# A change to a kernel

A Trainium2 kernel in raw Bass. Each change is traced through the code before it is run; then its result is given, and at the end why.

## The inputs

From the reference program:

~~~python
D_MODEL = 1024
BATCH = 1
SEQ = 256
DEPTH = 1
DEC_BATCH = 8
DEC_SEQ = 8
PAST_LEN = 2048
PAGE_SIZE = 128
S5_WIDTH = D_MODEL // 2
S5_GROUP = 16
S5_NGROUPS = S5_WIDTH // S5_GROUP
S5_STATE = 64
RWKV_WIDTH = D_MODEL - S5_WIDTH
RWKV_HEAD = 64
RWKV_HEADS = RWKV_WIDTH // RWKV_HEAD
RWKV_IN = 4 * RWKV_WIDTH
IN_WIDTH = S5_WIDTH + RWKV_IN
MIX_WIDTH = S5_WIDTH + RWKV_WIDTH
LORA_DECAY = 64
LORA_AAA = 64
LORA_GATE = 128
DECAY_SCALE = 0.6065306597
N_MEM = 256
MEM_HEADS = 4
MEM_HEAD_DIM = D_MODEL // MEM_HEADS
MEM_SCALE = MEM_HEAD_DIM ** -0.5
N_EXPERTS = 32
TOP_K = 4
D_FF = D_MODEL
SWIGLU_LIMIT = 7.0
SWIGLU_ALPHA = 1.702
MOE_BLOCK = 128
RMS_EPS = 1e-5
GN_EPS = 64e-5
kernel_name = "hymba_s5_rwkv7_memxattn_moe_step"
~~~

## The kernel

This version passes the check below. Parts that the changes do not touch are left out, as marked.

~~~python
from contextlib import ExitStack
import numpy as np
import concourse.bass as bass
from concourse import mybir
F32 = mybir.dt.float32
U32 = mybir.dt.uint32
I32 = mybir.dt.int32
ALU = mybir.AluOpType
ACT = mybir.ActivationFunctionType
AX = mybir.AxisListType
P = 128
D = 1024
KT = D // P
TP, NB, TS = 256, 8, 8
T = TP + NB * TS
NM = 256
W5 = 512
CT = W5 // P
GC, NS = 16, 64
BL = 8
NBL = T // BL
PBL = TP // BL
PAIRS = 4
HN = 64
# ... lines 25 to 28 left out
NE, TOPK, FF = 32, 4, 1024
CAP = 64
PASSES = T // CAP
TT = 3
SCALE = MD ** -0.5
LIMIT, ALPHA = 7.0, 1.702
DECAY = 0.6065306597
RMS_EPS, GN_EPS = 1e-5, 64e-5
TWO_PI_HI, TWO_PI_LO = 6.28125, float(2 * np.pi - 6.28125)
ROUND = 12582912.0
VEC = {}
for _name, _n in (("norm_mix_g", 8), ("norm_ca_g", 8), ("norm_mem_g", 8), ("norm_ffn_g", 8), ("s5_d", 4), ("s5_glu_b", 4),
                  ("rwkv_mu", 24), ("rwkv_w0", 4), ("rwkv_a0", 4), ("rwkv_k_k", 4), ("rwkv_k_a", 4), ("rwkv_r_k", 4),
                  ("rwkv_ln_w", 4), ("rwkv_ln_b", 4), ("prev", 128)):
    VEC[_name] = (sum(n for _, n in VEC.values()), _n)
NVEC = sum(n for _, n in VEC.values())
CON = {}
for _name, _n in (("ident", 128), ("headones", 128), ("ones", 128), ("level", 6 * 64), ("strict", 128), ("incl", 128),
                  ("seqmask", 8), ("carry", T), ("window", T), ("iota", 128), ("earlier", 128), ("sign", 1),
                  ("ident64", 64), ("onerow", 64)):
    CON[_name] = (sum(n for _, n in CON.values()), _n)
# ... lines 50 to 58 left out
CHUNK = 2048
# ... lines 60 to 65 left out
FIRST = {k: PRE.index(k) for k in dict.fromkeys(PRE)}
# ... lines 67 to 74 left out
SLOT, EXPERT_SLOT = _slots()
# ... lines 76 to 79 left out
class Regions:
    def __init__(self, at):
        self.at = at
    def take(self, n):
        self.at += n
        return self.at - n
# ... lines 86 to 91 left out
XT, VECO, CONO, SMWO = (_keep.take(n) for n in (KT * T, NVEC, NCON, NSMW))
MK, MV, MEMT = (_keep.take(2048) for _ in range(3))
WORK = _keep.at
_w = Regions(WORK)
N1, UWIN, FO, EO, S5O, PWO, UT = (_w.take(n) for n in (KT * T, 8 * T, 1024, 1024, NS5P, 448, CT * (T + 7)))
X0T, YL, KKO, MIX, PEND, SHIFT = (_w.take(n) for n in (T, T, 256, KT * T, 48, 144))
RW += [N1 + ROW * i for i in range(8)]
CAO = RW[10]
TOTAL = 53200
_w = Regions(WORK)
NT, QT, PROB, SPROB, PT, SPT, OT = (_w.take(n) for n in (KT * T, KT * T, 2048, 512, 2048, 512, KT * T))
# ... lines 103 to 114 stand in the diff
IN_ORDER = "kzrv"
MIX_ORDER = ([("load", 0), ("load", 1), ("f", 0), ("memnorm", 0)] + _tiles("in", "k", 0, 4) + [("win", 0), ("par", 0), ("c", 0)] + _tiles("in", "z", 0, 2)
             + [("f", 1), ("blk", 0), ("y", 0), ("win", 1)] + _tiles("in", "z", 2, 4)
# ... lines 118 to 147 left out
FILLERS = ["mk6", "mk7"] + MEM_V
def job_names():
# ... lines 150 to 169 left out
    yield from [f"bo{i}" for i in TILES4]
    yield from rwkv_names()
    yield from FILLERS
    yield from [f"me{i}" for i in TILES4]
    yield from [f"va{i}" for i in TILES4]
    yield from [f"o{n}" for n in range(8)]
    yield from ["q0", "q1", "ss_c"] + [f"q{n}" for n in range(2, 8)]
    yield from [f"sp{h}" for h in range(MH)]
    yield from [f"sb{i}" for i in range(2)]
    yield from [f"tp{i}" for i in range(4)]
    yield "tb"
# ... lines 181 to 191 stand in the diff
          ("u_", 1), ("us", 0), ("sf", 0), ("", 0.5))
def _fill():
    units, at, due, fill = [(job, k) for job in FILLERS for k in range(KT)], 0, 0.0, {}
    for job in RWKV_JOBS:
        due += next(rate for prefix, rate in _RATES if job.startswith(prefix))
        n = len(units) if job == RWKV_JOBS[-1] else int(due)
        fill[job] = units[at:n]
        at = max(at, n)
# ... lines 200 to 202 left out
def _banks():
    job, uses, at = {}, [0] * 8, 0
    for name in job_names():
# ... lines 206 to 211 stand in the diff
            bank, at = at % 8, at + 1
        job[name] = (bank, uses[bank])
        uses[bank] += 1
    return job, uses
JOB, _uses = _banks()
BANK_USES = list(_uses)
# ... lines 218 to 222 left out
def build(nc, a, o):
    with ExitStack() as ctx:
        BIG = ctx.enter_context(nc.sbuf_tensor("big", [P, TOTAL], F32))
        ps = [ctx.enter_context(nc.psum_tensor(f"bank{i}", [P, 512], F32)) for i in range(8)]
        u_dram = nc.dram_tensor("u_windows", [W5, T + 7], F32)
        sems = {}
        def S(name):
            if name not in sems:
                sems[name] = ctx.enter_context(nc.semaphore(name))
            return sems[name]
        psum_full = [S(f"psum_full{i}") for i in range(8)]
        psum_free = [S(f"psum_free{i}") for i in range(8)]
        ring_full = [S(f"ring_full{i}") for i in range(SLOTS)]
        def view(at, *shape, lo=0, hi=P):
            n = int(np.prod(shape))
            v = BIG[lo:hi, at:at + n]
            names = "abcd"[:len(shape)]
            if len(shape) == 1:
                return v
            return v.rearrange(f"p ({' '.join(names)}) -> p {' '.join(names)}", **dict(zip(names, shape)))
        def con(name, lo=0, hi=P):
            at, n = CON[name]
            return BIG[lo:hi, CONO + at:CONO + at + n]
        def vec(name, i=0):
            at, _ = VEC[name]
            return BIG[:, VECO + at + i:VECO + at + i + 1]
# ... lines 249 to 252 left out
        def over(ap, axis, n):
            v = ap.unsqueeze(axis)
            shape = list(v.shape)
            shape[axis] = n
            return v.to_broadcast(shape)
        class Steps:
            def __init__(self, eng, own):
                self.eng, self.own, self.count = eng, S(own), {}
            def __call__(self, ins, signal=None):
# ... lines 262 to 264 left out
                ins.then_inc(sem, 1)
                self.eng.wait_ge(sem, self.count[key])
            def read_out(self, ins, job):
                bank, n = JOB[job]
                ins.then_inc(psum_free[bank], 1)
                self.eng.wait_ge(psum_free[bank], n + 1)
        def computed(eng, job):
            bank, n = JOB[job]
            eng.wait_ge(psum_full[bank], n + 1)
            return ps[bank]
        def stored(eng, job):
            bank, n = JOB[job]
            eng.wait_ge(psum_free[bank], n + 1)
        xT, n1 = view(XT, KT, T), view(N1, KT, T)
# ... lines 279 to 303 left out
        shift = view(SHIFT, 4, CT, NB + 1)
# ... lines 305 to 316 left out
        def all_passes(eng, expert, next_pass=None):
# ... lines 318 to 320 left out
            with eng.Fori(1, PASSES) as p:
                with eng.If(most > p * CAP):
                    if next_pass:
                        next_pass(p)
                    with eng.Fori(0, NE) as e:
                        expert(p * NE + e, e)
        nT, qT, oT, rx2 = view(NT, KT, T), view(QT, KT, T), view(OT, KT, T), view(RX, T)
        prob, sprob = view(PROB, MH, 2, NM), view(SPROB, 2, NM)
# ... lines 329 to 342 stand in the diff
        idxf, g4, gsum = view(SCR + 336, TT, 8), view(SCR + 360, TT, 4), view(SCR + 372, TT)
# ... lines 344 to 349 stand in the diff
            sp.dma_start(xT, a["xT"]).then_inc(S("x_in"), 16)
            sp.dma_start(view(CONO, NCON), a["consts"]).then_inc(S("consts_in"), 16)
            sp.dma_start(view(VECO, NVEC), a["vecs"]).then_inc(S("vecs_in"), 16)
# ... lines 353 to 370 left out
            def expert_dst(j):
                at = EXPERT_SLOT[j] * CHUNK
                return view(at, CHUNK) if j < 8 else view(at, 2, D)
# ... lines 374 to 386 stand in the diff
                    if j == 7:
                        sp.wait_ge(psum_full[1], it + BANK_USES[1])
                    elif j == 11:
                        sp.wait_ge(psum_full[4], it * 2 + (BANK_USES[4] - 1))
# ... lines 391 to 394 left out
            with sp.Fori(1, NE) as e:
                load_expert(e, e)
            most = most_tokens(sp)
            with sp.Fori(1, PASSES) as p:
                with sp.If(most > p * CAP):
# ... lines 400 to 407 stand in the diff
            sp.wait_ge(S("s5_stored"), 16)
            sp.wait_ge(S("y_out"), 16 * TT)
        @block.tensor
        def _(pe):
            def start_job(job):
                for filler, k in FILL_AT.get(job, ()):
                    fill(filler, k)
                bank, n = JOB[job]
                if n:
                    pe.wait_ge(psum_free[bank], n)
                return ps[bank]
            def end_job(ins, job):
                ins.then_inc(psum_full[JOB[job][0]], 1)
# ... lines 421 to 437 left out
            ones, ident, headones = con("ones"), con("ident"), con("headones")
# ... lines 439 to 461 left out
            def s5_block(ct):
# ... lines 463 to 466 left out
                for q in range(PAIRS):
                    for g in range(2):
                        for ri, e in ((0, E_r), (1, E_i)):
                            at = (ri * PAIRS + q) * NBL
# ... lines 471 to 493 left out
            def fill(job, k):
                b = start_job(job) if k == 0 else ps[JOB[job][0]]
                if job.startswith("mk"):
                    n = int(job[2])
                    ins = mm(b[:, 0:NM], chunk(FIRST["memk"] + n // 2, 2, KT, P)[:, n % 2, k, :], memT[:, k, :],
                             start=(k == 0), stop=(k == KT - 1))
                else:
                    q, t = int(job[2]), int(job[3])
                    ins = mm(b[:, 0:256], memT[:, k, t * P:(t + 1) * P], chunk(FIRST["memv"] + q, KT, 256)[:, k, :],
# ... lines 503 to 728 left out
            for g in range(2):
                for half in range(2):
                    stored(pe, f"ob{g}{half}")
                    b = start_job(f"ox{g}{half}")
                    for n in range(4):
                        at = half * 512 + n * P
                        last = nc.tensor.transpose(b[:, n * P:(n + 1) * P], srow[:, g, at:at + P], ident)
                    end_job(last, f"ox{g}{half}")
            stored(pe, "ox11")
# ... lines 738 to 740 left out
            sums("ss_f", nT, T, ones)
            pe.wait_ge(S("x2g"), KT)
            b = start_job("lgt")
# ... lines 744 to 764 stand in the diff
                for s in range(t + 1):
                    last = mm(b[:, t * NE:(t + 1) * NE], con("earlier") if s == t else ones, mask[:, s, :], start=(s == 0), stop=(s == t))
            end_job(last, "pos")
            b = start_job("cnt")
            for s in range(TT):
                last = mm(b[:, 0:NE], ones, mask[:, s, :], start=(s == 0), stop=(s == TT - 1))
            end_job(last, "cnt")
            sides = [(0, slice(0, CAP)), (1, slice(CAP, 2 * CAP))]
            def gather():
                for t in range(TT):
                    for s, part in sides:
                        last = mm(ps[2][part, :], sel[:, t, :], htok[:, t, s * 512:s * 512 + 512], start=(t == 0), stop=(t == TT - 1))
                last.then_inc(psum_full[2], 1)
            def gathered():
                for k in range(4):
                    last = nc.tensor.transpose(ps[2][:, k * P:(k + 1) * P], hrow[:, k * P:(k + 1) * P], ident)
# ... lines 781 to 788 stand in the diff
            stored(pe, "th21")
# ... lines 790 to 801 stand in the diff
                    w = view(slot * CHUNK, CHUNK)
                    for bank in (0, 1):
                        for s, part in sides:
                            at = bank * FF + s * 512
                            last = mm(ps[bank][part, :], xte[:, k, :], w[:, at:at + 512], start=False, stop=(k == KT - 1))
                        if k == KT - 1:
# ... lines 808 to 818 stand in the diff
                pe.wait_ge(S("activated"), it + 1)
# ... lines 820 to 832 stand in the diff
                        pe.wait_ge(ring_full[slot], it * 16 + 16 * (USES[slot] + 1))
# ... lines 834 to 856 stand in the diff
            af = nc.scalar.activation
            act.wait_ge(S("x_in"), 16)
            for k in range(KT):
                step(af(xsq[:, k, :], xT[:, k, :], ACT.Square), "xsq")
            stored(act, "ss_x")
            step(af(view(YL, T), view(YL, T), ACT.Sqrt), "rx_sqrt")
            stored(act, "ss_m")
            step(af(view(KKO, NM), view(KKO, NM), ACT.Sqrt), "rm_sqrt")
            act.wait_ge(S("s5p_in"), 16)
            step(af(s5p("dt", 16), s5p("dt", 16), ACT.Exp), "s5_dt")
# ... lines 867 to 870 left out
            def copy(dst, job, src=None):
                b = computed(act, job)
                step.read_out(af(dst, b[:, 0:T] if src is None else src(b), ACT.Identity), job)
# ... lines 874 to 877 left out
            def s5_params(ct):
# ... lines 879 to 883 left out
                dst = view(KKO, PAIRS, 2, 32)
                step(af(dst[:, :, 0, 0:16], b[:, :, 0:16], ACT.Identity))
                step.read_out(af(dst[:, :, 1, 16:32], b[:, :, 16:32], ACT.Identity), f"kk{ct}")
            def load_windows(ct):
                if ct >= 2:
                    computed(act, f"loc{ct - 2}")
                for tap in range(BL):
                    src = bass.AP(u_dram, ct * P * (T + 7) + tap, [[T + 7, GC], [GC * (T + 7), 8], [1, T]])
                    act.dma_start(uwins[ct % 2][tap * GC:(tap + 1) * GC], src).then_inc(S(f"uwin_in{ct % 2}"), 16)
# ... lines 893 to 933 left out
            act.dma_start(o["s5"], s5fin).then_inc(S("s5_stored"), 16)
            act.wait_ge(S("shifts"), 4)
            act.dma_start(o["shift"], shift).then_inc(S("stores"), 16)
            reached = [0]
            def fillers(job=None):
                while reached[0] < len(RWKV_JOBS) and (job is None or reached[0] <= RWKV_JOBS.index(job)):
                    for f in FILL_DONE[RWKV_JOBS[reached[0]]]:
                        dst = mkT[:, int(f[2]), :] if f.startswith("mk") else mv[:, int(f[3]), int(f[2]) * 256:int(f[2]) * 256 + 256]
# ... lines 942 to 961 left out
            act.dma_start(o["wkv_p"], M[:, PC - 1]).then_inc(S("wkv_p_stored"), 16)
# ... lines 963 to 972 left out
            act.dma_start(o["wkv_s"], m0).then_inc(S("wkv_stored"), 16)
# ... lines 974 to 982 left out
            mx, sm = view(STAT, 16), view(STAT + 16, 16)
            for h in range(MH):
                act.wait_ge(S("neg_max"), h + 1)
                b = computed(act, f"sp{h}")
                for t in range(2):
                    i = 2 * h + t
                    ins = af(prob[:, h, t, :], b[:, t * NM:(t + 1) * NM], ACT.Exp, bias=mx[:, i:i + 1], scale=SCALE, accum_out=sm[:, i:i + 1])
# ... lines 990 to 1002 left out
            for g in range(2):
                for half in range(2):
                    b = computed(act, f"ox{g}{half}")[:, :].rearrange("p (n i r) -> p n i r", n=4, i=4)
                    for n in (0, 2):
                        h = (4 * half + n) // 2
                        dst = oT[:, 4 * half + n:4 * half + n + 2, TP + 32 * g:TP + 32 * g + 32].rearrange("p n (i t) -> p n i t", i=4)
                        ins = af(dst, b[:, n:n + 2, :, h * TS:(h + 1) * TS], ACT.Identity)
                        step.read_out(ins, f"ox{g}{half}") if n else step(ins)
            for n in range(KT):
                stored(act, f"co{n}")
                step(af(nT[:, n, :], xT[:, n, :], ACT.Square), "x2sq")
                step(af(hT[:, n, :], xT[:, n, :], ACT.Identity, scale=vec("norm_ffn_g", n)), "x2g")
            computed(act, "co7")
            act.dma_start(gfin, bass.AP(a["final_g"].tensor, 0, [[0, P], [1, D]])).then_inc(S("gfin_in"), 16)
            act.dma_start(rbias, bass.AP(a["router_b"].tensor, 0, [[0, P], [1, NE]])).then_inc(S("rbias_in"), 16)
# ... lines 1018 to 1061 stand in the diff
            tt, ts = nc.gpsimd.tensor_tensor, nc.gpsimd.tensor_scalar
            pool.wait_ge(S("mem_in"), 16)
            step(tt(memsq, memT, memT, ALU.mult), "memsq")
            step(nc.gpsimd.memset(uT[:, :, 0:7], 0.0), "u_pad")
# ... lines 1066 to 1068 left out
            def advance(dst, src, lr, li, n):
                a_r = over(lr, 2, n)
                a_i = over(li, 2, n)
# ... lines 1072 to 1107 left out
        def _(dve):
            step = Steps(dve, "dve_steps")
            v = nc.vector
            tt, ts, stt, cp = v.tensor_tensor, v.tensor_scalar, v.scalar_tensor_tensor, v.tensor_copy
# ... lines 1112 to 1179 left out
            def rows(lo, hi):
# ... lines 1181 to 1190 left out
            prev = view(VECO + VEC["prev"][0], 4, CT, NB)
# ... lines 1192 to 1371 left out
            for c in range(PC):
# ... lines 1373 to 1376 left out
                scale = over(pend[:, :, c], 2, HN)
# ... lines 1378 to 1424 left out
            mx, sm = view(STAT, 16), view(STAT + 16, 16)
# ... lines 1426 to 1433 left out
            for h in range(MH):
                stored(dve, f"sp{h}")
                step(v.reciprocal(sm[:, 2 * h:2 * h + 2], sm[:, 2 * h:2 * h + 2]))
                step(tt(prob[:, h], prob[:, h], over(sm[:, 2 * h:2 * h + 2], 2, NM), mul), "prob")
            for g in range(2):
                stored(dve, f"sb{g}")
                step(v.reciprocal(sm[:, 8 + g:9 + g], sm[:, 8 + g:9 + g]))
                step(ts(sprob[:, g, :], sprob[:, g, :], sm[:, 8 + g:9 + g], None, mul), "prob")
            for n in range(KT):
                b = computed(dve, f"co{n}")
# ... lines 1444 to 1455 stand in the diff
            dve.wait_ge(S("rbias_in"), 16)
            b = computed(dve, "lt")
            step(tt(logit[:, 0:2], b[:, 0:2 * NE].rearrange("p (t e) -> p t e", t=2), over(rbias, 1, 2), add))
            step(tt(logit[0:tile_rows[2], 2], b[0:tile_rows[2], 2 * NE:3 * NE], rbias[0:tile_rows[2], :], add))
            step(cp(rxt[:, 0:2], b[:, TT * NE:TT * NE + 2]))
            step.read_out(cp(rxt[0:tile_rows[2], 2:3], b[0:tile_rows[2], TT * NE + 2:TT * NE + 3]), "lt")
# ... lines 1462 to 1464 left out
            step(cp(idxf, idx_u))
# ... lines 1466 to 1477 left out
            step(tt(gate, gate, over(g4[:, :, 0], 2, NE), mul))
            tabt = tab.rearrange("p e s -> p s e")
            b = computed(dve, "pos")[:, 0:TT * NE].rearrange("p (t e) -> p t e", t=TT)
            step.read_out(stt(eg, b, 1.0, mask, add, mul), "pos")
            step(ts(tabt[:, 0:TT, 0:NE], eg, -1.0, None, add))
            step(cp(cur[:, 0:TT], tab[:, 0, 0:TT]))
            step(tt(sel, over(con("iota")[:, 0:CAP], 1, TT), over(cur[:, 0:TT], 2, CAP), ALU.is_equal), "selected")
            for j in range(1, TOPK):
                step(tt(eq, expert_no, over(idxf[:, :, j], 2, NE), ALU.is_equal))
                step(tt(eq, eq, over(g4[:, :, j], 2, NE), mul))
# ... lines 1488 to 1500 stand in the diff
                cp(cur[:, 7:8], tab[:, 0, 0:1])
            CHAIN = 2
            def expert(it, e):
                n = [0]
                def chain(ins):
# ... lines 1506 to 1518 stand in the diff
                ts(hg, ps[0][:, :], LIMIT, None, ALU.min).then_inc(psum_free[0], 1)
                dve.wait_ge(psum_full[1], it + (BANK_USES[1] + 1))
                ts(hu, ps[1][:, :], LIMIT, -LIMIT, ALU.min, ALU.max).then_inc(psum_free[1], 1)
                dve.wait_ge(psum_free[0], it + (BANK_USES[0] + 1))
                dve.wait_ge(psum_free[1], it + (BANK_USES[1] + 1))
                chain(stt(hu, hu, 1.0, hg, add, mul))
# ... lines 1525 to 1548 stand in the diff
def _columns(v):
    return v.reshape(-1, 128).T
def _constants(np_):
# ... lines 1552 to 1554 left out
    c["ident"][p, p] = 1
    c["headones"][:] = p[:, None] // 64 == p[None, :] // 64
    c["ones"][:] = 1
# ... lines 1558 to 1562 left out
    c["seqmask"][:] = s // TS == np_.arange(NB)[None, :]
    tok = np_.arange(T)
    c["carry"][:] = np_.where(tok < TP, tok % CH != 0, tok % TS != 0)[None, :]
    c["window"][:] = tok[None, :] % BL >= BL - 1 - p[:, None] // GC
    c["iota"][:] = (np_.arange(128) % CAP)[None, :]
    c["earlier"][:] = p[:, None] < p[None, :]
    c["ident64"][:] = s == t
    c["onerow"][0, :] = 1
    return np_.concatenate([c[n] for n in CON], axis=1)
def _pack(table, parts, rows, np_):
    out = np_.zeros((rows, sum(n for _, n in table.values())), np_.float32)
    for name, part in parts.items():
        at, n = table[name]
        part = np_.asarray(part)
        out[:part.shape[0], at:at + n] = part.reshape(part.shape[0], n)
    return out
def _layout(x, np_):
    w_in = x["w_in"][0]
    u, r, k, v, z = (w_in[:, i * 512:(i + 1) * 512] for i in range(5))
    kc = x["cache_mem_k"][0].reshape(NB, NM, KT, P).transpose(0, 3, 2, 1).reshape(NB, P, -1)
    vc = x["cache_mem_v"][0].reshape(NB, 2, P, D).transpose(0, 2, 1, 3).reshape(NB, P, -1)
# ... lines 1584 to 1589 left out
    prev = x["state_rwkv_shift"][0].reshape(NB, 4, CT, P).transpose(3, 1, 2, 0).reshape(P, -1)
# ... lines 1591 to 1600 left out
    h0 = np_.stack([x[n][0].reshape(NB, 16, 2, NS).transpose(2, 3, 1, 0) for n in ("state_s5_re", "state_s5_im")], axis=2)
    s5p = {"lr": per_state(x["s5_lambda_re"][0]), "li": per_state(x["s5_lambda_im"][0]),
           "dt": per_state(np_.broadcast_to(x["s5_log_dt"][0][:, None], (32, NS))),
           "br": per_state(x["s5_b_re"][0]), "bi": per_state(x["s5_b_im"][0]),
           "cr": cpad["s5_c_re"], "ci": cpad["s5_c_im"], "h0": h0.reshape(P, -1)}
    up = lambda w: w[0].reshape(CT, P, -1).transpose(1, 0, 2).reshape(P, -1)
    smw = {"w1": up(x["rwkv_w1"]), "a1": up(x["rwkv_a1"]), "g1": up(x["rwkv_g1"]), "w2": x["rwkv_w2"][0], "a2": x["rwkv_a2"][0],
           "g2": x["rwkv_g2"][0], "router_w": x["router_w"][0].reshape(KT, P, NE).transpose(1, 0, 2).reshape(P, -1)}
    m0 = x["state_rwkv_wkv"][0].reshape(NB, CT, 2, HN, HN).transpose(2, 4, 1, 0, 3).reshape(P, CT, NB, HN)
    return {
        "xT": tokens.T.reshape(KT, P, T).transpose(1, 0, 2), "memT": x["mem_prompt"][0].T.reshape(KT, P, NM).transpose(1, 0, 2),
        "dense": dense, "vecs": _pack(VEC, vecs, P, np_), "consts": _constants(np_), "smw": _pack(SMW, smw, P, np_),
        "s5p": _pack(S5P, s5p, P, np_), "m0": m0, "w_gu": x["ex_w_gu"][0], "w_down": x["ex_w_down"][0], "b_gu": x["ex_b_gu"][0][list(range(NE)) + [0]],
        "b_down": x["ex_b_down"][0], "router_b": x["router_b"][0].reshape(1, NE), "final_g": x["norm_final_g"].reshape(1, D),
    }
_OUTS = {"y": (P, TT, D), "s5": (P, 2, 16, NB + 1), "shift": (P, 4, CT, NB + 1), "wkv_p": (P, CT, HN), "wkv_s": (P, CT, NB, HN),
         "mem_k": (P, KT, NM), "mem_v": (P, 2, D)}
def kernel(**inputs):
    import numpy as _np
    import concourse.bacc as _bacc
    from concourse import mybir as _mybir
    from concourse.bass_utils import run_bass_kernel_spmd as _run
# ... lines 1623 to 1626 left out
        arrays[f"in_{name}"] = arr
        a[name] = nc.dram_tensor(f"in_{name}", arr.shape, _mybir.dt.from_np(arr.dtype), kind="ExternalInput").ap()
    o = {name: nc.dram_tensor(f"out_{name}", shape, _mybir.dt.float32, kind="ExternalOutput").ap() for name, shape in _OUTS.items()}
    build(nc, a, o)
    r = _run(nc, [arrays], core_ids=[0])
    g = {name: r.results[0][f"out_{name}"] for name in _OUTS}
    y = g["y"].transpose(1, 0, 2).reshape(TT * P, D)
    s5 = g["s5"].reshape(2, NS, 2, 16, NB + 1).transpose(2, 4, 3, 0, 1).reshape(2, NB + 1, 32, NS)
    shift = g["shift"].transpose(3, 1, 2, 0).reshape(NB + 1, 4 * W5)
    wkv = lambda w: w.transpose(3, 2, 0, 4, 1).reshape(-1, 8, HN, HN)
    wkv_p = wkv(g["wkv_p"].reshape(2, HN, CT, 1, HN))
    wkv_s = wkv(g["wkv_s"].reshape(2, HN, CT, NB, HN))
    mk = g["mem_k"].transpose(2, 1, 0).reshape(1, 1, NM, MH, MD)
    mv = g["mem_v"].transpose(1, 0, 2).reshape(1, 1, NM, MH, MD)
    c = _np.ascontiguousarray
    return (c(y[:TP].reshape(1, TP, D)), c(y[TP:T].reshape(NB, TS, D)), c(s5[0, None, :1]), c(s5[1, None, :1]), c(shift[None, :1]),
            c(wkv_p[None]), c(mk), c(mv), c(s5[0, None, 1:]), c(s5[1, None, 1:]), c(shift[None, 1:]), c(wkv_s[None]))
~~~

## The check

Each version is built for the chip and then run in the instruction-level simulator with its race detector on. The run must end, and the outputs must be finite and agree with the reference within bounds. A version can fail by a data race, a semaphore race, a deadlock, NaN or inf, wrong values, a read of memory that it has not written, or a refusal by the build. The simulator fills memory that was never written with NaN and refuses most reads of bytes that still belong to an earlier tile.

## Change 1, to the kernel above

~~~diff
--- before.py
+++ after.py
@@ -103,12 +103,11 @@
 QBLK = MEMT
 RX, STAT = TOTAL - 400, TOTAL - 80
 assert _w.at <= RX and SHIFT + 144 <= RX
-HTOK, YACC = MK, MK + TT * D
+HTOK = MK
 _w = Regions(PROB)
-(BIAS, XTE, HG, HU, SIG, HACT, ACTT, YB, SELG, SEL, GTT, TAB, CUR, GFIN, RB, SCR) = (
-    _w.take(n) for n in (2 * FF, KT * CAP, 512, 512, 512, 512, 512, 512, TT * P, TT * CAP, TT * P, 6 * (NE + 1), 8, D, NE, 1200))
-assert _w.at <= TOTAL
-BDOWN = NT
+(BIAS, XTE, HG, HU, SIG, HACT, ACTT, YB, SELG, SEL, GTT, TAB, CUR, GFIN, RB, SCR, BDOWN, GATET, ROWS) = (
+    _w.take(n) for n in (FF, KT * CAP, 512, 512, 512, 512, 512, 512, TT * P, TT * CAP, T, 6 * (NE + 1), 8, D, NE, 1200, 2 * P, T, 72))
+assert _w.at <= RX
 assert SCAN + 1024 <= SLOTS * CHUNK and RW[19] + ROW <= X0T and _w.at <= TOTAL
 def _tiles(kind, name, lo, hi):
     return [(kind, f"{name}{i}" if name else i) for i in range(lo, hi)]
@@ -181,11 +180,10 @@
     yield from [f"op{n}" for n in range(8)]
     yield from [f"{a}{g}{h}" for a in ("ob", "ox") for g in range(2) for h in range(2)]
     yield from [f"co{n}" for n in range(8)]
-    yield from ["ss_f", "lgt"]
-    yield from [f"tx{t}{h}" for t in range(TT) for h in range(2)]
-    yield "lt"
+    yield from ["ss_f", "lgt", "lt"]
     yield from [f"th{t}{h}" for t in range(TT) for h in range(2)]
-    yield from ["pos", "cnt"]
+    yield from ["pos", "cnt", "gt"]
+    yield from [f"bd{i}{r}" for i in range(2) for r in range(4)]
 RWKV_JOBS = list(rwkv_names())
 _RATES = (("tb0", KT), ("t", 0.32), ("gb", 0.4), ("gk", 0.4), ("y0_0", 4), ("y0", 0.6), ("y1", 0.6), ("dt1", 0.5), ("dx1", 0.5),
           ("y2", 0.45), ("dt2", 0.45), ("dx2", 0.45), ("yy", 1), ("ys", 2), ("y", 0.36), ("d", 0.36), ("hh", 1), ("m_0", 3), ("m_", 2),
@@ -206,6 +204,10 @@
         assert name not in job
         if name in FILLERS:
             bank = 6 + FILLERS.index(name) % 2
+        elif name == "gt":
+            bank = 3
+        elif name.startswith("bd"):
+            bank = 4 + int(name[3])
         elif name in RWKV_JOBS:
             bank = RWKV_JOBS.index(name) % 6
         else:
@@ -329,14 +331,16 @@
         pT, spT = view(PT, MH, 2, TP), view(SPT, 2, 2, P)
         srow = view(PROB, 2, D)
         qblk = view(QBLK, KT, NB, MH * TS)
-        hT, htok, yacc = view(QT, KT, T), view(HTOK, TT, D), view(YACC, TT, D)
-        bias, xte = view(BIAS, 2 * FF), view(XTE, KT, CAP)
+        hT, htok = view(QT, KT, T), view(HTOK, TT, D)
+        ysqT, yout = view(QT, KT, T), view(HTOK, TT, D)
+        bias, xte = view(BIAS, FF), view(XTE, KT, CAP)
         hg, hu, sig, hact = (view(x, 512) for x in (HG, HU, SIG, HACT))
         actT, yb = view(ACTT, 4, P), view(YB, 512)
-        selg, sel, gtt = view(SELG, TT, P), view(SEL, TT, CAP), view(GTT, TT, P)
+        selg, sel, gtt = view(SELG, TT, P), view(SEL, TT, CAP), view(GTT, T)
         tab, cur = view(TAB, NE + 1, 6), view(CUR, 8)
         hrow = view(SCR + 584, 512)
-        gfin, rbias, bdown = view(GFIN, D), view(RB, NE), view(BDOWN, D)
+        gfin, rbias, bdown, gateT = view(GFIN, D), view(RB, NE), view(BDOWN, 2, P), view(GATET, T)
+        biasrow, quarters, ysum = view(ROWS, CAP), view(ROWS + CAP, 1), view(GATET, T)
         logit, mask, gate = (view(SCR + 96 * i, TT, NE) for i in range(3))
         top, idx = view(SCR + 288, TT, 8), view(SCR + 312, TT, 8)
         idx_u = idx.bitcast(U32)
@@ -344,6 +348,8 @@
         eq, eg = view(SCR + 384, TT, NE), view(SCR + 480, TT, NE)
         lgt, rxt = view(SCR + 600, T, hi=NE), view(SCR + 376, TT)
         tile_rows = [P, P, T - 2 * P]
+        gate4 = view(SELG, TT, P)
+        SCATTER_BANKS = ((6, 7), (3, 5), (4, 2), (6, 7))
         block = ctx.enter_context(nc.Block())
         @block.sync
         def _(sp):
@@ -374,13 +380,17 @@
             for j in range(EXPERT_CHUNKS):
                 computed(sp, LAST_JOB[NPRE - EXPERT_CHUNKS + j])
                 sp.dma_start(expert_dst(j), expert_chunk(j, 0)).then_inc(ring_full[EXPERT_SLOT[j]], 16)
+            computed(sp, "co7")
+            for r in range(4):
+                sp.dma_start(BIG[32 * r:32 * r + 32, BDOWN:BDOWN + 2 * P], a["b_down"][:, r * 2 * P:(r + 1) * 2 * P]).then_inc(S("bdown_in"), 16)
             sp.wait_ge(S("bias_zero"), 1)
-            sp.dma_start(BIG[0:1, BIAS:BIAS + 2 * FF], a["b_gu"][0:1, :]).then_inc(S("bias_in"), 16)
+            for half in range(2):
+                sp.dma_start(BIG[32 * half:32 * half + 1, BIAS:BIAS + FF], a["b_gu"][0:1, half * FF:half * FF + FF]).then_inc(S("bias_in"), 16)
             def load_bias(it, e):
                 sp.wait_ge(S("bias_used"), it + 1)
-                sp.dma_start(BIG[0:1, BDOWN:BDOWN + D], a["b_down"][bass.ds(e, 1), :]).then_inc(S("bdown_in"), 16)
-                sp.dma_start(BIG[0:1, BIAS:BIAS + 2 * FF], a["b_gu"][bass.ds(e + 1, 1), :]).then_inc(S("bias_in"), 16)
-            sp.wait_ge(S("bdown_zero"), 1)
+                for half in range(2):
+                    sp.dma_start(BIG[32 * half:32 * half + 1, BIAS:BIAS + FF],
+                                 a["b_gu"][bass.ds(e + 1, 1), half * FF:half * FF + FF]).then_inc(S("bias_in"), 16)
             load_bias(0, 0)
             def load_expert(it, e):
                 for j in range(EXPERT_CHUNKS):
@@ -400,8 +410,8 @@
                     with sp.Fori(0, NE) as e:
                         load_expert(p * NE + e, e)
             for t in range(TT):
-                sp.wait_ge(S("final"), t + 1)
-                sp.dma_start(o["y"][:, t], view(HTOK, TT, D)[:, t]).then_inc(S("y_out"), 16)
+                sp.wait_ge(S("final"), 2 * t + 2)
+                sp.dma_start(o["y"][:, t], yout[:, t]).then_inc(S("y_out"), 16)
             sp.wait_ge(S("stores"), 16 * 3)
             sp.wait_ge(S("wkv_p_stored"), 16)
             sp.wait_ge(S("wkv_stored"), 16)
@@ -744,21 +754,19 @@
             for k in range(KT):
                 last = mm(b[0:NE, 0:T], smw("router_w", KT, NE)[:, k, :], hT[:, k, :], start=(k == 0), stop=(k == KT - 1))
             end_job(last, "lgt")
-            for nm, src in (("tx", xT), ("th", hT)):
-                if nm == "th":
-                    stored(pe, "lgt")
-                    b = start_job("lt")
-                    for t in range(TT):
-                        rows = slice(t * P, t * P + tile_rows[t])
-                        mm(b[0:tile_rows[t], t * NE:(t + 1) * NE], lgt[:, rows], ident[0:NE, 0:NE], start=True, stop=True)
-                        last = mm(b[0:tile_rows[t], TT * NE + t:TT * NE + t + 1], rx2[0:NE, rows], ident[0:NE, 0:1], start=True, stop=True)
-                    end_job(last, "lt")
-                for t in range(TT):
-                    for h in range(2):
-                        b = start_job(f"{nm}{t}{h}")
-                        for i in range(4):
-                            last = nc.tensor.transpose(b[0:tile_rows[t], i * P:(i + 1) * P], src[:, 4 * h + i, t * P:t * P + tile_rows[t]], ident)
-                        end_job(last, f"{nm}{t}{h}")
+            stored(pe, "lgt")
+            b = start_job("lt")
+            for t in range(TT):
+                rows = slice(t * P, t * P + tile_rows[t])
+                mm(b[0:tile_rows[t], t * NE:(t + 1) * NE], lgt[:, rows], ident[0:NE, 0:NE], start=True, stop=True)
+                last = mm(b[0:tile_rows[t], TT * NE + t:TT * NE + t + 1], rx2[0:NE, rows], ident[0:NE, 0:1], start=True, stop=True)
+            end_job(last, "lt")
+            for t in range(TT):
+                for h in range(2):
+                    b = start_job(f"th{t}{h}")
+                    for i in range(4):
+                        last = nc.tensor.transpose(b[0:tile_rows[t], i * P:(i + 1) * P], hT[:, 4 * h + i, t * P:t * P + tile_rows[t]], ident)
+                    end_job(last, f"th{t}{h}")
             pe.wait_ge(S("mask"), 1)
             b = start_job("pos")
             for t in range(TT):
@@ -781,8 +789,9 @@
                 last.then_inc(psum_full[2], 1)
             def start_bias():
                 for bank in (0, 1):
+                    row = slice(32 * bank, 32 * bank + 32)
                     for s, part in sides:
-                        last = mm(ps[bank][part, :], con("onerow"), bias[:, bank * FF + s * 512:bank * FF + s * 512 + 512], start=True, stop=False)
+                        last = mm(ps[bank][part, :], biasrow[row, :], bias[row, s * 512:s * 512 + 512], start=True, stop=False)
                 last.then_inc(S("bias_used"), 1)
             pe.wait_ge(psum_free[2], BANK_USES[2])
             pe.wait_ge(S("selected"), 1)
@@ -790,12 +799,24 @@
             gather()
             for bank in (0, 1):
                 pe.wait_ge(psum_free[bank], BANK_USES[bank])
-            pe.wait_ge(S("bias_in"), 16)
+            pe.wait_ge(S("bias_in"), 32)
             start_bias()
             pe.wait_ge(psum_free[2], BANK_USES[2] + 1)
             gathered()
+            pe.wait_ge(S("gates"), 1)
+            b = start_job("gt")
+            for t in range(TT):
+                last = nc.tensor.transpose(b[:, t * P:t * P + tile_rows[t]], gate4[0:tile_rows[t], t, :], ident[0:tile_rows[t], 0:tile_rows[t]])
+            end_job(last, "gt")
+            stored(pe, "gt")
+            pe.wait_ge(S("bdown_in"), 16 * 4)
+            for i in range(2):
+                for r in range(4):
+                    row = slice(32 * r, 32 * r + 32)
+                    b = start_job(f"bd{i}{r}")
+                    end_job(mm(b[:, 0:T], bdown[row, i, :], gateT[row, :], start=True, stop=True), f"bd{i}{r}")
             def expert(it, e):
-                pe.wait_ge(psum_free[2], it * 2 + (BANK_USES[2] + 2))
+                pe.wait_ge(S("xte_copied"), it + 1)
                 for k in range(KT):
                     slot = EXPERT_SLOT[k]
                     pe.wait_ge(ring_full[slot], it * 16 + 16 * (USES[slot] + 1))
@@ -808,11 +829,12 @@
                             last.then_inc(psum_full[bank], 1)
                     if k < KT - 1:
                         last.then_inc(S("chunk_used"), 1)
-                pe.wait_ge(psum_free[5], it + BANK_USES[5])
+                pe.wait_ge(psum_free[5], it * 2 + BANK_USES[5])
                 pe.wait_ge(S("weighted"), it + 1)
                 for t in range(TT):
                     last = nc.tensor.transpose(ps[5][:, t * P:(t + 1) * P], selg[:, t, :], ident)
                 last.then_inc(psum_full[5], 1)
+                pe.wait_ge(psum_free[2], it * 2 + (BANK_USES[2] + 1))
                 pe.wait_ge(S("selected"), it + 2)
                 gather()
                 pe.wait_ge(psum_free[3], it * 2 + BANK_USES[3])
@@ -820,13 +842,10 @@
                 for k in range(4):
                     last = nc.tensor.transpose(ps[3][:, k * P:(k + 1) * P], hact[:, k * P:(k + 1) * P], ident)
                 last.then_inc(psum_full[3], 1)
-                pe.wait_ge(psum_free[2], it * 2 + (BANK_USES[2] + 3))
+                pe.wait_ge(psum_free[2], it * 2 + (BANK_USES[2] + 2))
                 gathered()
                 pe.wait_ge(psum_free[3], it * 2 + (BANK_USES[3] + 1))
                 pe.wait_ge(psum_free[4], it * 2 + BANK_USES[4])
-                pe.wait_ge(S("bdown_in"), it * 16 + 16)
-                for s, part in sides:
-                    mm(ps[4][part, :], con("onerow"), bdown[:, s * 512:s * 512 + 512], start=True, stop=False)
                 for k in range(KT):
                     slot = EXPERT_SLOT[8 + k // 2]
                     if k % 2 == 0:
@@ -834,23 +853,45 @@
                     w = view(slot * CHUNK, 2, D)
                     for s, part in sides:
                         last = mm(ps[4][part, :], actT[:, k % 4, (k // 4) * CAP:(k // 4 + 1) * CAP], w[:, k % 2, s * 512:s * 512 + 512],
-                                  start=False, stop=(k == KT - 1))
+                                  start=(k == 0), stop=(k == KT - 1))
                     if k == KT - 1:
                         last.then_inc(psum_full[4], 1)
                     elif k % 2:
                         last.then_inc(S("chunk_used"), 1)
                 for bank in (0, 1):
                     pe.wait_ge(psum_free[bank], it + (BANK_USES[bank] + 1))
-                pe.wait_ge(S("bias_in"), it * 16 + 32)
+                pe.wait_ge(S("bias_in"), it * 32 + 64)
                 start_bias()
                 pe.wait_ge(psum_free[4], it * 2 + (BANK_USES[4] + 1))
-                pe.wait_ge(psum_free[5], it + (BANK_USES[5] + 1))
-                for t, banks, at in ((0, (6, 7), 0), (1, (3, 4), 1), (2, (6, 7), 1)):
-                    for bank in banks:
-                        pe.wait_ge(psum_free[bank], it * 2 + (BANK_USES[bank] + at))
+                pe.wait_ge(psum_free[5], it * 2 + (BANK_USES[5] + 1))
+                pe.wait_ge(S("xte_copied"), it + 2)
+                for i, banks in enumerate(SCATTER_BANKS):
+                    if banks == (6, 7):
+                        for bank in banks:
+                            pe.wait_ge(psum_free[bank], it * 2 + (BANK_USES[bank] + (i > 0)))
                     for s, part in sides:
-                        mm(ps[banks[s]][:, :], gtt[part, t, :], yb[part, :], start=True, stop=True).then_inc(psum_full[banks[s]], 1)
+                        mm(ps[banks[s]][:, 0:T], yb[part, i * P:(i + 1) * P], gtt[part, :], start=True, stop=True).then_inc(psum_full[banks[s]], 1)
             all_passes(pe, expert)
+            def y_tokens(t):
+                for h in range(2):
+                    for i in range(4):
+                        last = nc.tensor.transpose(ps[2 + 2 * t + h][0:tile_rows[t], i * P:(i + 1) * P],
+                                                   xT[:, 4 * h + i, t * P:t * P + tile_rows[t]], ident)
+                last.then_inc(S("y_tok"), 1)
+            pe.wait_ge(S("experts_done"), 1)
+            y_tokens(0)
+            y_tokens(1)
+            for half in range(2):
+                for k in (0, 2, 1, 3):
+                    pe.wait_ge(S("y_sq" if k < 2 else "y_sq_dve"), 2 * half + k % 2 + 1)
+                    last = mm(ps[6][32 * k:32 * k + 32, 0:T], ones[:, 0:32], ysqT[:, 4 * half + k, :], start=(half == 0), stop=(half == 1))
+            last.then_inc(S("y_sum"), 1)
+            pe.wait_ge(S("y_sum_copied"), 1)
+            for t in range(TT):
+                last = mm(ps[7][0:tile_rows[t], t:t + 1], ysum[:, t * P:t * P + tile_rows[t]], quarters, start=True, stop=True)
+            last.then_inc(S("y_sum_tok"), 1)
+            pe.wait_ge(S("y_var"), 1)
+            y_tokens(2)
         @block.scalar
         def _(act):
             step = Steps(act, "act_steps")
@@ -1018,44 +1059,41 @@
             stored(act, "ss_f")
             step(af(rx2, rx2, ACT.Sqrt), "rf_sqrt")
             act.wait_ge(S("stores"), 16 * 3)
-            act.wait_ge(S("tok_zero"), 2)
-            for dst, nm in ((yacc, "tx"), (htok, "th")):
-                if nm == "th":
-                    stored(act, "lt")
-                for t in range(TT):
-                    for h in range(2):
-                        b, rows = computed(act, f"{nm}{t}{h}"), slice(0, tile_rows[t])
-                        factor = rxt[rows, t:t + 1] if nm == "th" else 1.0
-                        step.read_out(af(dst[rows, t, h * 512:h * 512 + 512], b[rows, :], ACT.Identity, scale=factor), f"{nm}{t}{h}")
+            act.wait_ge(S("tok_zero"), 1)
+            stored(act, "lt")
+            for t in range(TT):
+                for h in range(2):
+                    b, rows = computed(act, f"th{t}{h}"), slice(0, tile_rows[t])
+                    step.read_out(af(htok[rows, t, h * 512:h * 512 + 512], b[rows, :], ACT.Identity, scale=rxt[rows, t:t + 1]), f"th{t}{h}")
             act.wait_ge(S("top_shifted"), 1)
             step(af(g4, g4, ACT.Exp), "top_exp")
-            def row_copies(it, part):
-                act.wait_ge(psum_full[2], it * 2 + (BANK_USES[2] + 1 + part))
-                if part == 0:
-                    ins = af(hrow, ps[2][:, :], ACT.Identity)
-                else:
-                    ins = af(xte.rearrange("p (s k) c -> p k s c", s=2), ps[2][:, :].rearrange("p (k s c) -> p k s c", k=4, s=2), ACT.Identity)
-                ins.then_inc(psum_free[2], 1)
-            row_copies(0, 0)
-            row_copies(0, 1)
+            def copy_row(at):
+                act.wait_ge(psum_full[2], at)
+                af(hrow, ps[2][:, :], ACT.Identity).then_inc(psum_free[2], 1)
+            def copy_xte(at):
+                act.wait_ge(psum_full[2], at)
+                af(xte.rearrange("p (s k) c -> p k s c", s=2), ps[2][:, :].rearrange("p (k s c) -> p k s c", k=4, s=2),
+                   ACT.Identity).then_inc(S("xte_copied"), 1)
+            copy_row(BANK_USES[2] + 1)
+            copy_xte(BANK_USES[2] + 2)
+            copy(gateT, "gt")
             def expert(it, e):
                 act.wait_ge(psum_free[0], it + (BANK_USES[0] + 1))
                 af(sig, hg, ACT.Sigmoid, scale=ALPHA).then_inc(S("sigmoid"), 1)
-                act.wait_ge(psum_full[5], it + (BANK_USES[5] + 1))
-                af(gtt, ps[5][:, 0:TT * P].rearrange("p (t n) -> p t n", t=TT), ACT.Identity).then_inc(psum_free[5], 1)
-                row_copies(it + 1, 0)
+                act.wait_ge(psum_full[5], it * 2 + (BANK_USES[5] + 1))
+                af(gtt, ps[5][:, 0:T], ACT.Identity).then_inc(psum_free[5], 1)
+                copy_row(it * 3 + (BANK_USES[2] + 3))
                 act.wait_ge(psum_full[3], it * 2 + (BANK_USES[3] + 1))
                 af(actT, ps[3][:, :].rearrange("p (k c) -> p k c", k=4), ACT.Identity).then_inc(psum_free[3], 1)
-                row_copies(it + 1, 1)
+                copy_xte(it * 3 + (BANK_USES[2] + 4))
                 act.wait_ge(psum_full[4], it * 2 + (BANK_USES[4] + 1))
                 af(yb, ps[4][:, :], ACT.Identity).then_inc(psum_free[4], 1)
             all_passes(act, expert)
-            sm = view(SCR + 1100, 16)
             act.wait_ge(S("experts_done"), 1)
-            for t in range(TT):
-                step(af(view(HG, D), yacc[:, t, :], ACT.Square, accum_out=sm[:, t:t + 1]), "y_sq")
+            for k in (0, 1, 4, 5):
+                step(af(ysqT[:, k, :], xT[:, k, :], ACT.Square), "y_sq")
             act.wait_ge(S("y_var"), 1)
-            step(af(sm[:, 0:TT], sm[:, 0:TT], ACT.Sqrt), "y_sqrt")
+            step(af(rxt, rxt, ACT.Sqrt), "y_sqrt")
         @block.gpsimd
         def _(pool):
             step = Steps(pool, "pool_steps")
@@ -1444,12 +1482,15 @@
                 step.read_out(tt(xT[:, n, :], xT[:, n, :], b[:, 0:T], add), f"co{n}")
                 if n == 2:
                     step(v.memset(bias, 0.0), "bias_zero")
+                    step(v.memset(view(ROWS, 72), 0.0))
+                    for r in range(4):
+                        step(v.memset(quarters[32 * r:32 * r + 1, :], 1.0))
+                    for r in range(2):
+                        step(v.memset(biasrow[32 * r:32 * r + 1, :], 1.0))
                 if n == 4:
                     dve.wait_ge(S("stores"), 16 * 3)
                     step(v.memset(htok[CAP:, TT - 1, :], 0.0), "tok_zero")
-                    step(v.memset(yacc[CAP:, TT - 1, :], 0.0), "tok_zero")
             token_factors("ss_f", "rf_sqrt")
-            step(v.memset(bdown, 0.0), "bdown_zero")
             b = computed(dve, "lgt")
             step.read_out(tt(lgt, b[0:NE, 0:T], rx2[0:NE, :], mul), "lgt")
             step(v.memset(logit, 0.0))
@@ -1488,13 +1529,17 @@
                 step(tt(gate, gate, eq, add))
             step(v.memset(gate[CAP:, TT - 1, :], 0.0))
             step(cp(tabt[:, TT:, 0:NE], gate))
+            step(cp(gate4.rearrange("p t (r e) -> p t r e", r=4), over(gate, 2, 4)), "gates")
             step(ts(tab[:, NE, 0:TT], tab[:, 0, 0:TT], -float(CAP), None, add))
             step(cp(tab[:, NE, TT:], tab[:, 0, TT:]))
             step(cp(cur[:, TT:2 * TT], tab[:, 0, TT:]))
             b = computed(dve, "cnt")
             step.read_out(v.reduce_max(gsum[:, 0:1], b[:, 0:NE], AX.X), "cnt")
             step(cp(most_i32[:, :], gsum[:, 0:1]), "counts")
-            stored(dve, "tx21")
+            for i in range(2):
+                for r in range(4):
+                    b = computed(dve, f"bd{i}{r}")
+                    step.read_out(tt(xT[:, 2 * r + i, :], xT[:, 2 * r + i, :], b[:, 0:T], add), f"bd{i}{r}")
             def next_pass(p):
                 ts(tab[:, :, 0:TT], tab[:, :, 0:TT], -float(CAP), None, add).then_inc(S("ranks_moved"), 1)
                 dve.wait_ge(S("ranks_moved"), p)
@@ -1506,13 +1551,13 @@
                     n[0] += 1
                     ins.then_inc(S("expert_steps"), 1)
                     dve.wait_ge(S("expert_steps"), it * CHAIN + n[0])
-                dve.wait_ge(psum_full[5], it + BANK_USES[5])
+                dve.wait_ge(psum_full[5], it * 2 + BANK_USES[5])
                 for t in range(TT):
                     ins = ts(selg[:, t, :], con("iota"), cur[:, t:t + 1], cur[:, TT + t:TT + t + 1], ALU.is_equal, mul)
                 ins.then_inc(S("weighted"), 1)
                 dve.wait_ge(S("weighted"), it + 1)
                 chain(cp(cur[:, 0:6], tab.rearrange("p e s -> p (e s)")[:, bass.ds(e * 6 + 6, 6)]))
-                dve.wait_ge(psum_full[2], it * 2 + (BANK_USES[2] + 1))
+                dve.wait_ge(psum_full[2], it * 3 + (BANK_USES[2] + 1))
                 tt(sel, over(con("iota")[:, 0:CAP], 1, TT), over(cur[:, 0:TT], 2, CAP), ALU.is_equal).then_inc(S("selected"), 1)
                 dve.wait_ge(psum_full[0], it + (BANK_USES[0] + 1))
                 dve.wait_ge(S("selected"), it + 2)
@@ -1525,24 +1570,34 @@
                 dve.wait_ge(S("sigmoid"), it + 1)
                 tt(hact, hu, sig, mul).then_inc(S("activated"), 1)
                 dve.wait_ge(S("activated"), it + 1)
-                for t, banks, at in ((0, (6, 7), 1), (1, (3, 4), 2), (2, (6, 7), 2)):
+                for i, banks in enumerate(SCATTER_BANKS):
                     for s, bank in enumerate(banks):
-                        dve.wait_ge(psum_full[bank], it * 2 + (BANK_USES[bank] + at))
-                        part = yacc[:, t, s * 512:s * 512 + 512]
-                        tt(part, part, ps[bank][:, :], add).then_inc(psum_free[bank], 1)
-                for bank in (3, 4, 6, 7):
-                    dve.wait_ge(psum_free[bank], it * 2 + (BANK_USES[bank] + 2))
+                        at = it * 3 + (BANK_USES[2] + 5) if bank == 2 else it * 2 + (BANK_USES[bank] + (1 if i == 0 else 2))
+                        dve.wait_ge(psum_full[bank], at)
+                        part = xT[:, 4 * s + i, :]
+                        tt(part, part, ps[bank][:, 0:T], add).then_inc(psum_free[bank], 1)
+                for bank in range(2, 8):
+                    dve.wait_ge(psum_free[bank], it * 2 + (BANK_USES[bank] + (3 if bank == 2 else 2)))
                 assert n[0] == CHAIN
             all_passes(dve, expert, next_pass)
             step(cp(cur[:, 6:7], cur[:, 0:1]), "experts_done")
-            sm = view(SCR + 1100, 16)
-            dve.wait_ge(S("y_sq"), TT)
-            step(ts(sm[:, 0:TT], sm[:, 0:TT], 1.0 / D, RMS_EPS, mul, add), "y_var")
+            for k in (2, 3, 6, 7):
+                step(tt(ysqT[:, k, :], xT[:, k, :], xT[:, k, :], mul), "y_sq_dve")
+            step(v.memset(rxt[CAP:, 2:3], 1.0))
+            dve.wait_ge(S("y_sum"), 1)
+            step(cp(ysum, ps[6][:, 0:T]), "y_sum_copied")
+            dve.wait_ge(S("y_sum_tok"), 1)
+            step(ts(rxt[:, 0:2], ps[7][:, 0:2], 1.0 / D, RMS_EPS, mul, add))
+            step(ts(rxt[0:CAP, 2:3], ps[7][0:CAP, 2:3], 1.0 / D, RMS_EPS, mul, add), "y_var")
             dve.wait_ge(S("y_sqrt"), 1)
-            step(v.reciprocal(sm[:, 0:TT], sm[:, 0:TT]))
+            step(v.reciprocal(rxt, rxt))
             dve.wait_ge(S("gfin_in"), 16)
             for t in range(TT):
-                step(stt(htok[:, t, :], yacc[:, t, :], sm[:, t:t + 1], gfin, mul, mul), "final")
+                dve.wait_ge(S("y_tok"), t + 1)
+                rows = slice(0, tile_rows[t])
+                for h in range(2):
+                    part = slice(h * 512, h * 512 + 512)
+                    step(stt(yout[rows, t, part], ps[2 + 2 * t + h][rows, :], rxt[rows, t:t + 1], gfin[rows, part], mul, mul), "final")
 def _stationary(w, np_):
     k, n = w.shape
     return np_.ascontiguousarray(w.reshape(k // 128, 128, n // 256, 2, 128).transpose(2, 1, 3, 0, 4)).reshape(n // 256, 128, -1)
~~~

### Trace

1. Hunks in order.
- Layout: YACC goes, BIAS halves to FF, GTT becomes T columns, and BDOWN, GATET and ROWS follow SCR.
- Job names: the tx jobs go, `gt` and eight `bd` jobs come.
- Banks: `gt` takes bank 3, `bd{i}{r}` takes bank 4+r.
- Views: ysqT on QT, yout on HTOK, ysum on GATET, gate4 on SELG, plus SCATTER_BANKS.
- SP: b_down loaded once in four DMAs, b_gu in two halves (partitions 0 and 32), y stores wait on 2t+2.
- PE: no tx; bias from 32-row tiles; gt and bd jobs; new counts on banks 2 and 5; transposed scatter into channel chunks; a new tail.
- ACT: `xte_copied` replaces one psum_free[2] increment; the squares change.
- DVE: ROWS memsets, gate4, bd adds, xT accumulation, tail.

2. Layout relative to PROB: BIAS 0, XTE 1024, HG 1536, SELG 4608, SEL 4992, GTT 5184, TAB 5504, CUR 5702, GFIN 5710, RB 6734, SCR 6766, BDOWN 7966, GATET 8222, ROWS 8542, end 8614. The old list ended at 9054, so no new ground is covered. OT is 5120 to 7680 and is still read by the co jobs when DVE writes ROWS at n == 2. ROWS lies above it. GFIN and RB lie inside OT, but their DMAs follow `computed(act, "co7")`.

3. Could BDOWN or ROWS hit the shift store, still in flight because ROWS is written before the `stores` wait? SHIFT is WORK + 12428 + NS5P; ROWS is WORK + 13662 to 13734 and BDOWN WORK + 13086 to 13342. The size table is left out. From `_layout`: 48 for lr, li, dt, 512 for br and bi, 256 for h0, and padded c parts. With 32 columns for each of 16 pairs (an inference from the padded kk halves), NS5P is 1840 and SHIFT starts at WORK + 14268, clear of both. The c width is not printed, so a small doubt stays.

4. Bias rows. The DVE memset of `bias` covers all partitions over FF columns, then the b_gu halves land on rows 0 and 32. `biasrow` has ones at rows 0 and 32 and zeros elsewhere, so the K=32 product gives exactly row `32 * bank`. biasrow is written after `bias_zero`; does PE see it? PE first waits `selected`, issued later by DVE, whose steps wait for each write. Closed.
Counts: first load 32, `load_bias(0,0)` makes 64, PE waits `it * 32 + 64`. `load_bias` waits `bias_used`, which itself needed the previous full count, so two loads never share a partial count.

5. Down bias. `gate4.rearrange(... r=4)` receives gate four times, so the transposed gateT row 32r+e holds the gate of expert e. bdown row 32r+e holds b_down[e, 256r : 256r+256], and `bdown[row, i, :]` is channel chunk 2r+i, the same xT chunk DVE adds to. The sum of gate times bias equals the former per-expert bias row. Gate rows above 64 in tile 2 are zeroed first. Each row tile r has its own bank 4+r, which meets the Trainium skill's PSUM rule that different row tiles must not write one bank together. Base partition 96 is a legal tile start.

6. Can the setup deadlock? PE waits selected, free[2], bias_in, then copy_row, gathered, `gates`, gt. DVE signals `gates` before its first bd wait and drains cnt without needing PE again. ACT does copy_row, copy_xte, `copy(gateT, "gt")`, the same order as PE. SP's `computed(sp, "co7")` needs nothing that SP issues later. SELG is reused for selg: DVE has by then read bd13, which PE issued after `stored(pe, "gt")`.

7. Bank 2, with B = BANK_USES[2]. Setup: full B+2, free B+1, xte_copied 1. Trip 0: PE waits xte_copied 1, then free B+1, and gathers (full B+3); copy_row waits B+3, free B+2; gathered waits B+2 (full B+4); copy_xte waits B+4, xte_copied 2; scatter waits xte_copied 2 (full B+5); DVE waits B+5, free B+3. Trip 1 gather waits 2+B+1 = B+3. At trip 31 the start is full B+95, free B+63; PE waits 62+B+1. ACT and DVE both increment free[2], but the PE waits order them, so no wait can be met by the wrong one.

8. Banks 3, 4, 5: full and free rise by two per trip. Bank 5: transpose waits 2it+B, scatter 2it+B+1 through the explicit wait, DVE waits full 2it+B+2. Banks 3 and 4 have their +1 waits before the scatter. Banks 6 and 7: i=0 waits +0, i=3 waits +1; DVE waits +1 then +2. SP's unchanged j == 11 wait, 2it+B-1, is the down product of trip it-1, since that is the first of bank 4's two. It closes.

9. Scatter values. `yb[part, i*P:(i+1)*P]` as stationary gives 128 channels of half s; `gtt[part, :]` gives T tokens. The result is chunk 4s+i, which DVE adds to. Side 0 reads rows 0 to 63 and side 1 rows 64 to 127, in separate banks. The down matmul's new `start=(k == 0)` replaces the removed bias start and applies once on each 64-partition side, so neither side clears the other's quadrants.

10. WAR on xte, hrow, gtt, yb and actT: each ACT overwrite waits a PE increment issued after the last reader. The skill says matmuls complete in program order. The DVE selg write waits full[5] at 2it+B, reached after the previous transposes.

11. Tail. DVE waits free on banks 2 to 7 before `experts_done`. ACT squares chunks 0, 1, 4, 5 and DVE 2, 3, 6, 7; PE's thresholds 2*half + k%2 + 1 match both orders. Each k owns one quadrant of bank 6 for the two-half accumulation. The quadrant's 32 rows repeat one partial sum; `quarters` has one 1 per quadrant, so the product is the full sum. It was zeroed and set at n == 2.
rxt rows 64 and up of column 2 are set to 1.0 before the square root. ysum reuses gateT after all bd reads.

12. Token transposes. Banks 2 to 5 are drained, and y_tokens(2) overwrites 6 and 7 only after `y_var`, past both DVE reads. yout replaces htok after y_tok, hence after the last gather. The unwritten rows of yout tile 2 hold the tok_zero memset. SP waits 2, 4, 6, two final steps per tile. The final `stt` has one PSUM tensor input.

13. No count, alias or operand fault is met. The riskiest new access is the shared use of bank 2 by gather, transpose and scatter; `pe.wait_ge(S("xte_copied"), it + 2)` with the free count 2it+B+1 closes it. The remaining doubt is in unprinted sizes (step 3) and helpers. The forecast is a pass.

Verdict before the run: it passes the check (chance of passing: 84 in 100).

### Result

The version passed the check. It also gave the right result on a Trainium2 chip.

## Why change 1 passed

A near version deadlocked:

~~~text
DeadlockException: Deadlock detected!
simulate(): machine quiescent with 9 timeline(s) still parked — deadlock:
  Core 0: PE waits for ACT, ACT waits for PE.
  The program has branches, so an instruction said to be still to come may never run.
  Core 0: PE is stuck at I-3512 (EventSemaphore, just before kernel.py:779): psum_free2 (Sem110) is 39 and must be >= 40. ACT I-4609 (Activation, kernel.py:1050) would add 1, but ACT is stuck at it; 5 more instructions would add to it.
[cut]
~~~

From that version to this one (the hunks that bear on the fault; 14 others are left out):

~~~diff
--- before.py
+++ after.py
@@ -205,4 +205,8 @@
         if name in FILLERS:
             bank = 6 + FILLERS.index(name) % 2
+        elif name == "gt":
+            bank = 3
+        elif name.startswith("bd"):
+            bank = 4 + int(name[3])
         elif name in RWKV_JOBS:
             bank = RWKV_JOBS.index(name) % 6
~~~

The riskiest place is the PE setup. `pe.wait_ge(psum_free[2], BANK_USES[2])` demands that every job counted on bank 2 has been read out, yet `gt` and the eight `bd` jobs start only after `gather()`, `start_bias()` and `gathered()`. The same holds for banks 0 and 1, waited on in full before `start_bias()`. `bank = 3` for `gt` and `bank = 4 + int(name[3])` for `bd` keep all nine jobs off banks 0 to 2, so those totals are already reachable.

The near version lacked both branches, so the nine jobs fell to `bank, at = at % 8, at + 1`. Nine consecutive jobs touch all eight banks, hence bank 2 was counted for a job still ahead of the waiting PE. Its message fits: `psum_free2` is 39 and must be 40. ACT, likely in `copy_row` waiting for the gather on `psum_full[2]`, cannot add the missing one. The wait is likely the first setup wait. The rule comes from the code: `BANK_USES` is a final total, so no job on that bank may be issued behind a wait for it.

After setup, bank 2 moves by three fulls and two frees a trip, with `xte_copied` guarding the remaining read.

The trace in hindsight. One detail is false: step 6 names `selected` before `free[2]`, while PE waits for `psum_free[2]` first. No conclusion depends on it. Step 6 decided the setup order, but only partly: it lists `free[2]` and `bias_in` without asking whether `BANK_USES[0]`, `BANK_USES[1]` and `BANK_USES[2]` count jobs still to be issued. Step 1 noted the pinned banks, and step 5 used them only for the row-tile rule, so the real danger was never put as a question. Step 7's counts recount correctly: full B+95 and free B+63 before trip 31, and the gather waits for B+63. Step 3 rested on the left-out width of the S5 table; the pass shows no harmful overlap in the run, without confirming the inferred 1840.

To carry over. When jobs are added to a kernel that waits for a bank's total number of uses, check for each such wait that no job counted in that total is issued after it on the same engine.
